# A change to a kernel

A Trainium2 kernel in raw Bass. Each change is traced through the code before it is run; then its result is given, and at the end why.

## The inputs

From the reference program:

~~~python
D_MODEL = 1024
BATCH = 1
SEQ = 2048
DEPTH = 2
GRID_W = 64
CTX_LEN = 256
HEAD_DIM = 64
ROPE_BASE = 10000.0
LN_EPS = 1e-5
A_HEADS = D_MODEL // 256
A_KV_HEADS = A_HEADS // 2
A_GROUP = A_HEADS // A_KV_HEADS
A_WIDTH = A_HEADS * HEAD_DIM
A_KV_WIDTH = A_KV_HEADS * HEAD_DIM
WINDOW = 128
B_HEADS = 3 * D_MODEL // 512
B_QK_DIM = 32
B_V_DIM = 2 * B_QK_DIM
B_QK_WIDTH = B_HEADS * 2 * B_QK_DIM
B_WIDTH = B_HEADS * B_V_DIM
Q_BLOCK = 128
C_HEADS = 3 * D_MODEL // 512
C_WIDTH = C_HEADS * HEAD_DIM
C_GATE_WIDTH = 2 * 2 * C_HEADS
CHUNK = 64
D_MIX = A_WIDTH + B_WIDTH + C_WIDTH
D_IN = 2 * A_WIDTH + 2 * A_KV_WIDTH + 2 * B_QK_WIDTH + 2 * B_WIDTH + 5 * C_WIDTH + C_GATE_WIDTH
ALPHA = (2 * DEPTH) ** 0.25
BETA = (8 * DEPTH) ** -0.25
kernel_name = "hymba_style_diffusion_hybrid_block"
_drawn_inputs = setup_inputs
def setup_inputs(seed: int = 0) -> dict:
    key = jax.random.key(seed)
    ks = jax.random.split(key, 16)
    def nrm(k, shape, s):
        return jax.random.normal(k, shape, jnp.float32) * s
    return {
        "x": nrm(ks[0], (BATCH, SEQ, D_MODEL), 1.0),
        "c": nrm(ks[1], (BATCH, D_MODEL), 1.0),
        "ctx": nrm(ks[2], (BATCH, CTX_LEN, D_MODEL), 1.0),
        "c_ctx": nrm(ks[3], (D_MODEL,), 1.0),
        "w_mod": nrm(ks[4], (DEPTH, D_MODEL, 3 * D_MODEL), 0.5 * D_MODEL ** -0.5),
        "b_mod": nrm(ks[5], (DEPTH, 3 * D_MODEL), 0.02),
        "w_in": nrm(ks[6], (DEPTH, D_MODEL, D_IN), D_MODEL ** -0.5),
        "attn_sink": nrm(ks[7], (DEPTH, A_HEADS), 0.5),
        "diff_lambda": nrm(ks[8], (DEPTH, 4, B_QK_DIM), 0.1),
        "diff_norm_g": 1.0 + nrm(ks[9], (DEPTH, B_V_DIM), 0.02),
        "mlstm_i_bias": nrm(ks[10], (DEPTH, 2, C_HEADS), 0.1),
        "mlstm_f_bias": jnp.linspace(3.0, 6.0, C_HEADS, dtype=jnp.float32) + nrm(ks[11], (DEPTH, 2, C_HEADS), 0.1),
        "mlstm_norm_g": 1.0 + nrm(ks[12], (DEPTH, C_WIDTH), 0.02),
        "w_out": nrm(ks[13], (DEPTH, D_MIX, D_MODEL), BETA * D_MIX ** -0.5),
        "ln_g": 1.0 + nrm(ks[14], (DEPTH, D_MODEL), 0.02),
        "ln_b": nrm(ks[15], (DEPTH, D_MODEL), 0.02),
    }
def setup_inputs(seed=0):
    import zlib
    import numpy as np
    out = dict(_drawn_inputs(seed))
    spreads = {}
    factors = {'ctx': 8.0,
     'c_ctx': 5.493,
     'b_mod': 8.0,
     'attn_sink': 64.0,
     'diff_lambda': 8.0,
     'diff_norm_g': 49.661,
     'mlstm_i_bias': 64.0,
     'mlstm_f_bias': 2.951,
     'mlstm_norm_g': 64.0}
    for name, (base, spread) in spreads.items():
        noise = np.random.default_rng([zlib.crc32(name.encode()), seed]).standard_normal(out[name].shape)
        drawn = base * np.exp(spread * noise) if base else spread * noise
        out[name] = jnp.asarray(drawn.astype(out[name].dtype))
    for name, factor in factors.items():
        out[name] = (out[name] * factor).astype(out[name].dtype)
    return out
~~~

## The kernel

This version passes the check below. Parts that the changes do not touch are left out, as marked.

~~~python
from contextlib import ExitStack
import numpy as np
import concourse.bass as bass
from concourse import mybir
F32 = mybir.dt.float32
BF16 = mybir.dt.bfloat16
ALU = mybir.AluOpType
ACT = mybir.ActivationFunctionType
AX = mybir.AxisListType
P = 128
DM = 1024
KT = DM // P
# ... lines 13 to 17 left out
HD = 64
A_HEADS, A_KV = 4, 2
B_HEADS, B_QK = 6, 32
C_HEADS = 6
# ... lines 22 to 59 left out
def modulation(k, l, names):
    nc, io, d, ps = k.nc, k.io, k.d, k.ps
    with ExitStack() as st:
# ... lines 63 to 67 left out
        w_ld, b_ld, done, added, stored, cols_ld = names["w_ld"], names["b_ld"], names["done"], names["added"], names["stored"], names["cols_ld"]
# ... lines 69 to 103 left out
def natural_project(k, l, hT, s):
    nc, io, d, ps = k.nc, k.io, k.d, k.ps
    with ExitStack() as st:
        sb = k.buffers(st)
        wn = sb("wn", [P, NCH, KT, CW])
        xt = sb("xt", [P, 2, DM])
# ... lines 110 to 113 left out
        w_ld, x_ld, n_st = s["w_ld"], s["x_ld"], s["n_st"]
        turned, h_ready, kept = s["turned"], s["h_ready"], s["kept"]
        prod, evac, v_free, z_free, n_ready = s["prod"], s["evac"], s["v_free"], s["z_free"], s["n_ready"]
# ... lines 117 to 179 left out
        def _(dve):
# ... lines 181 to 190 left out
            def gates(i, u):
# ... lines 192 to 200 left out
                nc.vector.tensor_tensor(nt[:, u, SC:NW], nt[:, u, SC:NW], sz[:, u, :], ALU.mult).then_inc(n_ready, 1)
# ... lines 202 to 217 left out
        def _(act):
            act.sem_inc(v_free, 3)
            def body(i, u):
                base = 12 * i + (6 * u + HEAD)
                act.wait_ge(n_st[u], 32 * i + 16)
                def chunk(c):
                    act.wait_ge(prod, base + (c + 1))
                chunk(0)
                nc.scalar.copy(nt[:, u, VA:SA], ps[:, 2, 0:P])
                nc.scalar.activation(nt[:, u, SA:VB], ps[:, 2, P:CW], ACT.Sigmoid).then_inc(evac, 1)
                chunk(1)
                nc.scalar.copy(nt[:, u, VB:SB], ps[:, 3, 0:CW]).then_inc(v_free, 1)
                chunk(2)
                nc.scalar.activation(nt[:, u, SB:VM], ps[:, 4, 0:CW], ACT.Sigmoid).then_inc(evac, 1)
                chunk(3)
                nc.scalar.copy(nt[:, u, VM:SC], ps[:, 5, 0:CW]).then_inc(v_free, 1)
                chunk(4)
                nc.scalar.activation(nt[:, u, SC:NW], ps[:, 6, 0:CW], ACT.Sigmoid).then_inc(v_free, 1)
                chunk(5)
                nc.scalar.activation(sz[:, u, :], ps[:, 7, 0:CW], ACT.Sigmoid).then_inc(evac, 1)
# ... lines 238 to 241 left out
        def _(pool):
            pool.sem_inc(kept, 2)
            with pool.Fori(0, PAIRS) as i:
                for u in range(2):
                    pool.wait_ge(h_ready, 2 * i + (u + 1))
                    nc.gpsimd.tensor_copy(hT[:, :, bass.ds(i * (2 * P) + u * P, P)], hs[:, u, :, :]).then_inc(kept, 1)
def transposed_project(k, l, hT, s, kinds, first, pairs, out):
# ... lines 249 to 252 left out
    NB = len(TB)
    R = sum(rope) * 4
    with ExitStack() as st:
# ... lines 256 to 264 left out
        w_ld, tab_ld, o_st, prod, evac, rot, rot_free, done, chain = (
            s["w_ld"], s["tab_ld"], s["o_st"], s["prod"], s["evac"], s["rot"], s["rot_free"], s["done"], s["chain"])
        which = 1 if split else 0
        blocks = [(u, b) for u in range(2) for b in range(NB)]
        @block.sync
        def _(sp):
            for u in range(2):
                sp.sem_inc(o_st[u], 16 * parts)
                sp.dma_start(wt[:, u, :, :], io["w_tr"][l, first + u, :, :, :]).then_inc(w_ld[u], 16)
# ... lines 274 to 276 left out
            def store(i, n, u, b):
                sp.wait_ge(done, 2 * NB * i + (n + 3))
                t0, w = TB[b]
                for dst, src in out(i, u, b, t0, w, ob[:, n % 2, :, 0:w]):
                    sp.dma_start(dst, src).then_inc(o_st[n % 2], 16)
            def turn(i, more):
                for n, (u, b) in enumerate(blocks):
                    store(i, n, u, b)
                    if b == NB - 1 and more:
                        sp.wait_ge(prod, 2 * NB * i + NB * (u + 1))
                        sp.dma_start(wt[:, u, :, :], io["w_tr"][l, bass.ds(2 * i + (first + 2 + u), 1), :, :, :]
                                     .rearrange("o p k n -> p (o k) n")).then_inc(w_ld[u], 16)
# ... lines 289 to 292 left out
            for u in range(2):
                sp.wait_ge(o_st[u], 16 * parts * (1 + NB * pairs))
# ... lines 295 to 301 left out
        def _(pe):
            if R:
                pe.wait_ge(tab_ld, 32)
            def body(i):
                r = 0
                for n, (u, b) in enumerate(blocks):
                    if b == 0:
                        pe.wait_ge(w_ld[u], 16 * i + 16)
                    t0, w = TB[b]
                    pe.wait_ge(evac, 2 * NB * i + (n + 1))
                    for j in range(KT):
                        mm = nc.tensor.matmul(ps[:, b, 0:w], wt[:, u, j, :], hT[:, j, t0:t0 + w],
                                              start=(j == 0), stop=(j == KT - 1))
                    mm.then_inc(prod, 1)
                    if rope[u] and b >= 1:
                        pe.wait_ge(evac, 2 * NB * i + (n + NB))
                        pe.wait_ge(rot_free, R * i + (r + 1))
                        nc.tensor.matmul(ps[:, 5 + r % 2, 0:512], perm[:], qs[:, (n - 1) % 2, 0:512],
                                         start=True, stop=True).then_inc(rot, 1)
                        r += 1
            loop(pe, body)
        @block.scalar
        def _(act):
            act.sem_inc(evac, NB)
            def body(i):
                for n, (u, b) in enumerate(blocks):
                    w = TB[b][1]
                    act.wait_ge(prod, 2 * NB * i + (n + 1))
                    act.wait_ge(done, 2 * NB * i + (n + 1))
                    nc.scalar.copy(qs[:, n % 2, 0:w], ps[:, b, 0:w]).then_inc(evac, 1)
            loop(act, body)
        @block.vector
        def _(dve):
            link = Chain(dve, chain)
            steps = 3 * 2 * NB + R
            dve.sem_inc(rot_free, 2)
            dve.sem_inc(done, 2)
            if R:
                dve.wait_ge(tab_ld, 32)
            def body(i):
                link.turn(steps * i)
                r = 0
                for n, (u, b) in enumerate(blocks):
# ... lines 345 to 348 left out
                    dve.wait_ge(o_st[v], 16 * parts * NB * i + 16 * parts * (n // 2 + 1))
                    if rope[u] and b < 4:
                        nc.vector.tensor_tensor(t1[:, v, 0:w], src, tab[:, 0, t0:t0 + w], ALU.mult)
                        dve.wait_ge(rot, R * i + (r + 1))
                        nc.vector.tensor_tensor(t2[:, v, 0:w], ps[:, 5 + r % 2, 0:w], tab[:, 1, t0:t0 + w],
                                                ALU.mult).then_inc(rot_free, 1)
# ... lines 355 to 369 left out
                    last.then_inc(done, 1)
# ... lines 371 to 378 left out
def mlstm_gates(k, l, s, cols, knat, v1):
    nc, io, d, ps = k.nc, k.io, k.d, k.ps
    with ExitStack() as st:
# ... lines 382 to 391 left out
        staged, turned, kept = s["staged"], s["turned"], s["kept"]
        @block.sync
        def _(sp):
# ... lines 395 to 408 left out
            with sp.Fori(0, NT // 2 - 1) as i:
                for u in range(2):
                    sp.wait_ge(turned, 2 * i + (u + 3))
# ... lines 412 to 424 left out
        def _(dve):
# ... lines 426 to 461 left out
            with dve.Fori(0, NT // 2) as i:
                for u in range(2):
                    dve.wait_ge(turned, 2 * i + (u + 1))
                    nc.vector.tensor_copy(turn[:, u, :, :], stat[:, :, bass.ds(i * (2 * P) + u * P, P)]).then_inc(staged, 1)
        @block.scalar
        def _(act):
# ... lines 468 to 476 left out
            act.sem_inc(kept, 2)
            with act.Fori(0, NT // 2) as i:
                for u in range(2):
                    act.wait_ge(turned, 2 * i + (u + 3))
# ... lines 481 to 485 left out
        def _(pe):
            pe.sem_inc(turned, 2)
            with pe.Fori(0, NT // 2) as i:
                for u in range(2):
# ... lines 490 to 496 left out
                    tr.then_inc(turned, 1)
def mlstm_states(k, l, s, cols, knat, v1, states):
    nc, io, d, ps = k.nc, k.io, k.d, k.ps
    with ExitStack() as st:
# ... lines 501 to 504 left out
        d_ld, weighed, prod, stepped = s["d_ld"], s["weighed"], s["prod"], s["stepped"]
        head = [(NT - 2, NT - 1, NT - 1, NT - 2), (NT - 1, NT - 2, 0, NTL - 1)]
        def steps(eng, body):
# ... lines 508 to 520 left out
        def _(pool):
            nc.gpsimd.memset(states[:, NT // 2:NTL, :, :, :], 0.0).then_inc(s["cleared3"], 1)
            def body(n, u, f, b, fn, bn):
                pool.wait_ge(prod, n + 1)
                for way, c in ((0, f), (1, b)):
                    op = nc.gpsimd.tensor_tensor(
                        kw[:, u, way, :, :], knat[:, bass.ds(c, 1), :].rearrange("p o (h e) -> p (o h) e", e=HD),
                        cols[:, bass.ds(c, 1), UPDATE, way * C_HEADS:(way + 1) * C_HEADS].rearrange("p o h -> p (o h)")
                        .unsqueeze(2).to_broadcast([P, C_HEADS, HD]), ALU.mult)
                op.then_inc(weighed, 1)
            steps(pool, body)
        @block.tensor
        def _(pe):
            pe.sem_inc(prod, 2)
            def body(n, u, f, b, fn, bn):
                pe.wait_ge(weighed, n + 1)
                pe.wait_ge(stepped, n + 1)
                for way, c in ((0, f), (1, b)):
                    for p in range(PAIRS_C):
                        mm = nc.tensor.matmul(ps[:, 2 * u + way, p * PV:(p + 1) * PV],
                                              kw[:, u, way, 2 * p:2 * p + 2, :].rearrange("p h e -> p (h e)"),
                                              v1[:, bass.ds(c, 1), 2 * p:2 * p + 2, :].rearrange("p o h e -> p (o h e)"),
                                              start=True, stop=True)
                mm.then_inc(prod, 1)
            steps(pe, body)
        @block.vector
        def _(dve):
            dve.sem_inc(stepped, 1)
# ... lines 549 to 552 left out
            def body(n, u, f, b, fn, bn):
                dve.wait_ge(prod, n + 3)
                dve.wait_ge(stepped, n + 2)
                for way, c, cn in ((0, f, fn), (1, b, bn)):
                    for p in range(PAIRS_C):
                        for h in range(2):
                            half, at = slice(64 * h, 64 * h + 64), slice(h * SV, (h + 1) * SV)
                            state = lambda c: states[half, bass.ds(c, 1), way, p, at].rearrange("p o e -> p (o e)")
                            op = nc.vector.scalar_tensor_tensor(
                                out=state(cn), in0=state(c), scalar=dec[half, way, p, bass.ds(c, 1)],
                                in1=ps[half, 2 * u + way, p * PV + h * SV:p * PV + (h + 1) * SV],
                                op0=ALU.mult, op1=ALU.add)
                op.then_inc(stepped, 1)
            steps(dve, body)
def mlstm_outputs(k, l, s, cols, v1, states):
    nc, io, d, ps = k.nc, k.io, k.d, k.ps
    with ExitStack() as st:
# ... lines 570 to 580 left out
        yt = sb("yt", [P, 2, C_HEADS * HD])
        block = st.enter_context(nc.Block())
        (m_ld, c_ld, y_st, cleared, logits, gated, scored, mixed, intra, inter, inter_free, chain, ready, y_done) = (
            s[n] for n in ("m_ld", "c_ld", "y_st", "cleared2", "logits", "gated", "scored", "mixed", "intra", "inter",
                           "inter_free", "den_steps", "ready", "y_done"))
        LOADS = 5
        @block.sync
        def _(sp):
            sp.dma_start(mask[:], io["causal"]).then_inc(m_ld, 16)
            sp.wait_ge(cleared, 1)
            def load(c, u):
                span = bass.ds(c * P, P)
                pairs = lambda j: d["qkc"][j, :, span].rearrange("(c p) t -> p c t", p=P)
                sp.dma_start(kt[:, u, :, :], pairs(1)).then_inc(c_ld[u], 16)
                sp.dma_start(qt[:, u, :, :], pairs(0)).then_inc(c_ld[u], 16)
                for h in range(2):
                    half = slice(64 * h, 64 * h + 64)
                    sp.dma_start(qd[half, u, :, h, :], pairs(0)[half, :, :]).then_inc(c_ld[u], 16)
                sp.dma_start(ur[:, u, :, :], d["u"][:, span].partition_broadcast(P)).then_inc(c_ld[u], 16)
            def store(c, u):
                sp.wait_ge(y_done, c + (1 + 2))
                sp.dma_start(d["y"][bass.ds(c * P, P), 640:DM], yt[:, u, :]).then_inc(y_st[u], 16)
            for u in range(2):
                sp.sem_inc(y_st[u], 16)
# ... lines 605 to 623 left out
        def _(pe):
# ... lines 625 to 643 left out
            def first():
                score(0, 0, 0)
                incoming(0, 0)
                within(0, 0)
            def body(c, u, i, more):
                if more:
                    score(c + 1, 1 - u, i + u)
                    pe.wait_ge(inter_free, 2 * c + 2)
                    incoming(c + 1, 1 - u)
                    within(c + 1, 1 - u)
# ... lines 654 to 663 left out
        def _(dve):
# ... lines 665 to 675 left out
            def mix(c, u):
                dve.wait_ge(scored, c + 1)
                dve.wait_ge(gated, c + 1)
                for way in range(2):
                    span = slice(way * C_HEADS, (way + 1) * C_HEADS)
                    nc.vector.tensor_tensor(mt[:, span, :].rearrange("p n t -> p (n t)"),
                                            ps[:, 0:2, :].rearrange("p b t -> p (b t)")[:, 0:C_HEADS * P],
                                            gate[:, u, span, :].rearrange("p n t -> p (n t)"), ALU.mult).then_inc(mixed, 1)
            def finish(c, u):
# ... lines 685 to 688 left out
                for way in range(2):
                    lo = way * C_HEADS
                    nc.vector.tensor_tensor(
# ... lines 692 to 694 left out
                        .to_broadcast([P, PAIRS_C, 2, SV]), ALU.mult).then_inc(inter_free, 1)
# ... lines 696 to 707 left out
            def first():
                logit(0, 0, 0)
                mix(0, 0)
            def body(c, u, i, more):
                if more:
                    logit(c + 1, 1 - u, i + u)
                finish(c, u)
                if more:
                    mix(c + 1, 1 - u)
            over_chunks(dve, first, body)
        @block.gpsimd
        def _(pool):
            pool.sem_inc(y_done, 2)
# ... lines 721 to 737 left out
def window(k, l, s):
# ... lines 739 to 741 left out
    with ExitStack() as st:
# ... lines 743 to 755 left out
        yt = sb("yt", [P, 2, A_HEADS * HD])
        block = st.enter_context(nc.Block())
        c_ld, ld, y_st, cleared, scored, maxed, chain, weighed, turned, ev_a, ev_d, summed, o_out, back, y_done = (
# ... lines 759 to 773 left out
        def _(sp):
# ... lines 775 to 779 left out
            def load(n, u, local):
                for g in range(A_KV):
                    sp.dma_start(qt[64 * g:64 * g + 64, u, 2 * g:2 * g + 2, :],
                                 d["qa"][g, :, bass.ds(n * P, P)].rearrange("(h e) t -> e h t", e=HD)).then_inc(ld[u], 16)
                if local:
                    sp.dma_start(kw[:, u, :], d["ka"][:, bass.ds(n * P, 3 * WIN)]).then_inc(ld[u], 16)
                    sp.dma_start(vw[:, u, :, :], d["va"][bass.ds(n * P, 3 * WIN), :].rearrange("(c p) v -> p c v", p=P)
                                 ).then_inc(ld[u], 16)
            def store(n, u):
                sp.wait_ge(y_done, n + 1)
                sp.dma_start(d["y"][bass.ds(n * P, P), 0:A_HEADS * HD], yt[:, u, :]).then_inc(y_st[u], 16)
            for u in range(2):
                sp.sem_inc(y_st[u], 16)
                load(u, u, True)
            def turn(i, local):
                for u in range(2):
                    sp.wait_ge(summed, 4 * i + (2 * u + 4))
# ... lines 797 to 806 left out
        def _(pe):
            pe.sem_inc(summed, 2)
            pe.sem_inc(turned, 2)
# ... lines 810 to 822 left out
            def turn(n, g, nk, more=None):
# ... lines 824 to 826 left out
                for t in range(nk):
                    bank, at = banks(nk)[t]
                    if t == 4 and more is not None:
                        pe.wait_ge(y_done, more)
# ... lines 831 to 833 left out
                tr.then_inc(turned, 1)
            def values(n, u, g, nk):
# ... lines 836 to 843 left out
                mm.then_inc(summed, 1)
# ... lines 845 to 849 left out
            def body(n, u, i, nk, mask, before):
                pe.wait_ge(ld[u], 64 * i + (64 if nk == 5 else 32))
                score(n, u, 0, nk, mask)
                if before:
                    pnk = 2 if (nk == 2 and u == 1) else 5
                    turn(n - 1, 1, pnk)
                    values(n - 1, 1 - u, 1, pnk)
                score(n, u, 1, nk, mask)
                if before:
                    turn_back(n - 1)
                turn(n, 0, nk, n if before else None)
                values(n, u, 0, nk)
# ... lines 862 to 867 left out
        def _(act):
            act.sem_inc(ev_a, 1)
            act.sem_inc(weighed, 2)
            def weigh(n, u, h, nk):
                act.wait_ge(maxed, 4 * n + (h + 2))
                act.wait_ge(turned, 2 * n + (h // 2 + 1))
# ... lines 874 to 878 left out
            def move(n, g, nk):
                act.wait_ge(turned, 2 * n + (g + 3))
                act.wait_ge(summed, 2 * n + (g + 1))
# ... lines 882 to 886 left out
            def body(n, u, i, nk, mask, before):
                weigh(n, u, 0, nk)
                weigh(n, u, 1, nk)
                if before:
                    move(n - 1, 1, 2 if (nk == 2 and u == 1) else 5)
                weigh(n, u, 2, nk)
                weigh(n, u, 3, nk)
                move(n, 0, nk)
            blocks(act, body, lambda n, nk: move(n - 1, 1, nk))
        @block.vector
        def _(dve):
# ... lines 898 to 902 left out
            nc.vector.tensor_scalar(nsink[:], sink[:], -1.0, None, ALU.mult).then_inc(maxed, 1)
            dve.wait_ge(maxed, 1)
            dve.sem_inc(ev_d, 1)
            dve.sem_inc(o_out, 1)
            def most(n, u, h, nk):
# ... lines 908 to 910 left out
                nc.vector.tensor_scalar(nm[:, u, h:h + 1], mx[:, u, h:h + 1], -SCALE, nsink[:, h:h + 1],
                                        ALU.mult, ALU.min).then_inc(maxed, 1)
            def move(n, g, nk):
                dve.wait_ge(turned, 2 * n + (g + 3))
                dve.wait_ge(summed, 2 * n + (g + 1))
# ... lines 916 to 919 left out
            def take_sums(n):
                dve.wait_ge(summed, 2 * n + 4)
                dve.wait_ge(back, n) if not isinstance(n, int) or n > 0 else None
                nc.vector.tensor_copy(ot[:], ps[:, 7, 0:2 * P]).then_inc(o_out, 1)
            def finish(n, u, turn_of):
# ... lines 925 to 929 left out
                nc.vector.tensor_tensor(
# ... lines 931 to 933 left out
                    ALU.mult).then_inc(y_done, 1)
            def body(n, u, i, nk, mask, before):
                link.turn(6 * n - 2 if before else 0)
                most(n, u, 0, nk)
                most(n, u, 1, nk)
                if before:
                    move(n - 1, 1, 2 if (nk == 2 and u == 1) else 5)
                    take_sums(n - 1)
                most(n, u, 2, nk)
                most(n, u, 3, nk)
                if before:
                    finish(n - 1, 1 - u, 16 * i + 16 * u)
                move(n, 0, nk)
# ... lines 947 to 953 left out
GB = 2
# ... lines 955 to 962 left out
def stack_loads(sp, sem, d, dst_q, dst_k, h, m, q_span, k_span):
    rows = bass.ds(h * (2 * B_QK) + m * B_QK, B_QK)
# ... lines 965 to 971 left out
def lambdas(k, l, s, nlam):
    nc, io = k.nc, k.io
    with ExitStack() as st:
        sb = k.buffers(st)
        lv, pv, e, li = sb("lv", [P, 4, B_QK]), sb("pv", [P, 2, B_QK]), sb("e", [P, 2]), sb("li", [P, 1])
        ld, steps, exps = s["lam_ld"], s["lam_steps"], s["lam_exps"]
        block = st.enter_context(nc.Block())
        @block.sync
        def _(sp):
            sp.dma_start(lv[:], io["diff_lambda"][l, :, :].partition_broadcast(P)).then_inc(ld, 16)
            sp.dma_start(li[:], io["lam_init"][l, 0:1].partition_broadcast(P)).then_inc(ld, 16)
        @block.vector
        def _(dve):
            link = Chain(dve, steps)
            dve.wait_ge(ld, 32)
# ... lines 987 to 993 left out
        def _(act):
            act.wait_ge(steps, 2)
            nc.scalar.activation(e[:], e[:], ACT.Exp).then_inc(exps, 1)
def differential(k, l, s, nlam):
    nc, io, d, ps = k.nc, k.io, k.d, k.ps
    SCALE = B_QK ** -0.5
    with ExitStack() as st:
# ... lines 1001 to 1012 left out
        yt = sb("yt", [P, 2, GB, HD])
        block = st.enter_context(nc.Block())
        s_ld, v_ld, y_st = s["s_ld"], s["v_ld"], s["y_st"]
        v_ready, cleared, scored, maxed, chain, weighed, mixed, turned, ev_a, ev_d, half_summed, summed, o_out, back, y_done = (
# ... lines 1017 to 1043 left out
        def _(sp):
# ... lines 1045 to 1052 left out
            def store(h, w, g, slot):
                sp.wait_ge(y_done, w + 1)
                sp.dma_start(d["y"][bass.ds(g * GQ, GQ), bass.ds(h * HD + 256, HD)].rearrange("(b p) e -> p b e", p=P),
                             yt[:, slot, :, :]).then_inc(y_st[slot], 16)
            for slot in range(2):
                sp.sem_inc(y_st[slot], 16)
                values(0, slot)
            stacks(0, 0)
            for half in range(2):
                sp.wait_ge(v_ld[half], 16)
                sp.sem_inc(v_ready[half], NG)
            sp.wait_ge(s_ld, 16 * STACK_LOADS)
            stacks(1, 1)
            for h in range(B_HEADS):
                more = h + 1 < B_HEADS
# ... lines 1068 to 1074 left out
                if more:
                    sp.wait_ge(summed, NG * (h + 1))
                    values(h + 1, 1)
                    for half in range(2):
                        sp.wait_ge(v_ld[half], 16 * (h + 2))
                        sp.sem_inc(v_ready[half], NG)
# ... lines 1081 to 1087 left out
        def _(pe):
# ... lines 1089 to 1099 left out
            def turn(n, v, pieces):
                for j in pieces:
# ... lines 1102 to 1112 left out
                    tr.then_inc(turned, 1)
            def values(w, slot, part):
# ... lines 1115 to 1127 left out
                if part == 3:
                    mm.then_inc(summed, 1)
# ... lines 1130 to 1164 left out
        def _(act):
            act.sem_inc(weighed, EX)
            act.sem_inc(ev_a, 1)
            def weigh(n, v, m, old):
                act.wait_ge(maxed, 2 * n + (m + 1))
                for e, (lo, hi, banks) in enumerate(EXP_PARTS):
                    if m == 0 and e == EX - 1 and old:
                        act.wait_ge(turned, 5 * (n - 2) + 5)
                    nc.scalar.activation(pr[:, v, m, lo:hi], row[:, lo:hi], ACT.Exp, bias=nm[:, v, m:m + 1],
                                         scale=SCALE, accum_out=sums[:, v, m, e:e + 1]).then_inc(weighed, 1)
            def move(n, at, j):
                t0, nt = PIECES[j]
                act.wait_ge(turned, 5 * n + (j + 1))
                nc.scalar.copy(pt[:, at // 2, t0:t0 + nt, (at % 2) * P:(at % 2 + 1) * P],
                               ps[:, 5 + j % 2, 0:nt * P].rearrange("p (t q) -> p t q", q=P)).then_inc(ev_a, 1)
            def body(h, hs, g, w, at):
                for b in at.blocks:
                    n, v = UB * w + b, b % 2
                    old, last = at.block(b - 2), at.block(b - 1)
                    if old:
                        move(n - 2, (b - 2) % UB, 2)
                    if not at.tail:
                        weigh(n, v, 0, old)
                    if old:
                        move(n - 2, (b - 2) % UB, 3)
                    if last:
                        if b % 2 == 1 and at.group(b // 2 - 2):
                            act.wait_ge(summed, 2 * w + (b // 2 - 1))
                        move(n - 1, (b - 1) % UB, 0)
                    if not at.tail:
                        weigh(n, v, 1, old)
                    if last:
                        move(n - 1, (b - 1) % UB, 1)
            turns(act, body)
        @block.vector
        def _(dve):
            link = Chain(dve, chain)
            for counter in (ev_d, o_out, back):
                dve.sem_inc(counter, 1)
# ... lines 1204 to 1206 left out
            def most(n, v, m):
# ... lines 1208 to 1214 left out
                nc.vector.tensor_scalar(nm[:, v, m:m + 1], mx[:, m, 2:3], mx[:, m, 3:4], -SCALE,
                                        ALU.max, ALU.mult).then_inc(maxed, 1)
# ... lines 1217 to 1223 left out
            def mix(v, lo, hi):
                nc.vector.scalar_tensor_tensor(out=pr[:, v, 0, lo:hi], in0=pr[:, v, 1, lo:hi], scalar=cc[:, v, :],
                                               in1=pr[:, v, 0, lo:hi], op0=ALU.mult, op1=ALU.add).then_inc(mixed, 1)
            def move(n, at):
                t0, nt = PIECES[4]
                dve.wait_ge(turned, 5 * n + 5)
                nc.vector.tensor_copy(pt[:, at // 2, t0:t0 + nt, (at % 2) * P:(at % 2 + 1) * P],
                                      ps[:, 5, 0:nt * P].rearrange("p (t q) -> p t q", q=P)).then_inc(ev_d, 1)
            def take_sums(w):
                dve.wait_ge(summed, w + 1)
                dve.wait_ge(back, w + 1)
                nc.vector.tensor_copy(ot[0:HD, :], ps[0:HD, 7, 0:GQ]).then_inc(o_out, 1)
            def finish(w, slot, stored, r):
                dve.wait_ge(back, w + 2)
                dve.wait_ge(y_st[slot], stored)
                nc.vector.tensor_tensor(yt[:, slot, :, :], ps[:, 5, 256:512].rearrange("p (b e) -> p b e", e=P)[:, :, 0:HD],
                                        recent[:, r:r + GB].unsqueeze(2).to_broadcast([P, GB, HD]), ALU.mult).then_inc(y_done, 1)
# ... lines 1241 to 1270 left out
def differential_context(k, l, s, nlam):
    nc, io, d, ps = k.nc, k.io, k.d, k.ps
    SCALE = B_QK ** -0.5
    QB = CTX // P
    with ExitStack() as st:
# ... lines 1276 to 1284 left out
        yt = sb("yt", [P, QB, B_HEADS, HD])
        block = st.enter_context(nc.Block())
        s_ld, y_st, cleared, scored, chain, weighed, turned, summed, back = (
# ... lines 1288 to 1296 left out
        def _(sp):
            def load(h, u):
                for m in range(2):
                    stack_loads(sp, s_ld[u], d, lambda m, a: qst[:, u, m, a, :], lambda m, a: kst[:, u, m, a, :], h, m, ctx, ctx)
                sp.dma_start(vt[:, u, :, :], d["nat"][SEQ:TOK, bass.ds(h * HD + VB, HD)].rearrange("(c p) v -> p c v", p=P)
                             ).then_inc(s_ld[u], 16)
            for u in range(2):
                load(u, u)
            with sp.Fori(0, B_HEADS // 2 - 1) as i:
                for u in range(2):
                    sp.wait_ge(summed, 2 * i + (u + 1))
                    load(2 * i + (u + 2), u)
            sp.wait_ge(chain, STEPS * B_HEADS)
            sp.dma_start(d["y"][ctx, 256:640].rearrange("(b p) e -> p b e", p=P),
                         yt[:].rearrange("p b h e -> p b (h e)")).then_inc(y_st, 16)
            sp.wait_ge(y_st, 16)
        @block.tensor
        def _(pe):
            pe.wait_ge(cleared, 1)
            def body(h, u, i):
                pe.wait_ge(s_ld[u], 16 * LOADS * i + 16 * LOADS)
                for b in range(QB):
                    for m in range(2):
                        for a in range(2):
                            mm = nc.tensor.matmul(ps[:, b, m * CTX:(m + 1) * CTX], qst[:, u, m, a, b * P:(b + 1) * P],
                                                  kst[:, u, m, a, :], start=(a == 0), stop=(a == 1))
                mm.then_inc(scored, 1)
                pe.wait_ge(chain, STEPS * h + 6)
                for t in range(QB):
                    for b in range(QB):
                        tr = nc.tensor.transpose(ps[:, 2, (2 * t + b) * P:(2 * t + b + 1) * P],
                                                 pr[:, b, 0, t * P:(t + 1) * P], k.ident[:])
                tr.then_inc(turned, 1)
                pe.wait_ge(chain, STEPS * h + 7)
                for t in range(QB):
                    mm = nc.tensor.matmul(ps[0:HD, 3, 0:CTX], vt[:, u, t, :], pt[:, t, :], start=(t == 0), stop=(t == QB - 1))
                mm.then_inc(summed, 1)
                pe.wait_ge(chain, STEPS * h + 8)
                for b in range(QB):
                    tr = nc.tensor.transpose(ps[:, 4, b * P:(b + 1) * P], ot[:, b * P:(b + 1) * P], k.ident[:])
                tr.then_inc(back, 1)
# ... lines 1338 to 1340 left out
            def body(h, u, i):
                act.wait_ge(chain, STEPS * h + 2)
                for b in range(QB):
                    for m in range(2):
                        nc.scalar.activation(pr[:, b, m, :], ps[:, b, m * CTX:(m + 1) * CTX], ACT.Exp,
                                             bias=nm[:, b, m:m + 1], scale=SCALE,
                                             accum_out=sums[:, b, m:m + 1]).then_inc(weighed, 1)
            heads(act, body)
        @block.vector
        def _(dve):
            link = Chain(dve, chain)
            nc.vector.memset(ot[:], 0.0).then_inc(cleared, 1)
            def body(h, u, i):
# ... lines 1354 to 1356 left out
                link(nc.vector.tensor_scalar(nm[:], mx[:], -SCALE, None, ALU.mult))
                dve.wait_ge(weighed, 4 * h + 4)
                link(nc.vector.reciprocal(rl[:], sums[:]))
                for b in range(QB):
                    op = nc.vector.scalar_tensor_tensor(out=cc[:, b, :], in0=sums[:, b, 0:1], scalar=nlam[:],
                                                        in1=rl[:, b, 1:2], op0=ALU.mult, op1=ALU.mult)
                link(op)
                for b in range(QB):
                    link(nc.vector.scalar_tensor_tensor(out=pr[:, b, 0, :], in0=pr[:, b, 1, :], scalar=cc[:, b, :],
                                                        in1=pr[:, b, 0, :], op0=ALU.mult, op1=ALU.add))
                dve.wait_ge(turned, h + 1)
                link(nc.vector.tensor_copy(pt[:].rearrange("p t q -> p (t q)"), ps[:, 2, :]))
                dve.wait_ge(summed, h + 1)
                link(nc.vector.tensor_copy(ot[0:HD, :], ps[0:HD, 3, 0:CTX]))
                dve.wait_ge(back, h + 1)
                link(nc.vector.tensor_tensor(yt[:, :, bass.ds(h, 1), :].rearrange("p b o e -> p b (o e)"),
                                             ps[:, 4, 0:CTX].rearrange("p (b t) -> p b t", b=QB)[:, :, 0:HD],
                                             rl[:, :, 0:1].to_broadcast([P, QB, HD]), ALU.mult))
                assert link.n == STEPS
            heads(dve, body)
def output(k, l, s):
    nc, io, d, ps = k.nc, k.io, k.d, k.ps
    NH = B_HEADS + C_HEADS
    A = A_HEADS * HD
    W = 512
    with ExitStack() as st:
        sb = k.buffers(st)
        wo = sb("wo", [P, KT, DM])
        gn = sb("gn", [P, NH, HD])
        keep = sb("keep", [P, 1])
        gate = sb("gate", [P, 2, DM])
        lng, lnb = sb("lng", [P, DM]), sb("lnb", [P, DM])
        xt, yt, gt = (sb(n, [P, 2, DM]) for n in ("xt", "yt", "gt"))
        sq = sb("sq", [P, 2, NH, HD])
        ss, sr, rr = (sb(n, [P, 2, NH]) for n in ("ss", "sr", "rr"))
        yT = sb("yT", [P, 2, KT, P])
        res = sb("res", [P, 2, DM])
        ot = sb("ot", [P, 2, DM])
# ... lines 1395 to 1405 stand in the diff
                for u in range(2):
                    body(2 * i + u, u, i, 0, True)
            for u in range(2):
                body(NTL - 2 + u, u, PAIRS - 2, 0, True)
            for u in range(2):
# ... lines 1411 to 1419 stand in the diff
            def store(t, u, latent):
                sp.wait_ge(done, t + 3)
                sp.dma_start(d["x"][bass.ds(t * P, P), :], ot[:, u, :]).then_inc(o_st[u], 16)
                if latent:
                    sp.dma_start(k.out[bass.ds(t * P, P), :], ot[:, u, :]).then_inc(o_st[u], 16)
# ... lines 1425 to 1430 stand in the diff
            sp.dma_start(keep[:], io["lam_keep"][l, 0:1].partition_broadcast(P)).then_inc(w_ld, 16)
            for r in range(2):
                sp.dma_start(gate[:, r, :], d["mod"][r, 2 * DM:].partition_broadcast(P)).then_inc(w_ld, 16)
            sp.dma_start(lng[:], io["ln_g"][l, :].partition_broadcast(P)).then_inc(w_ld, 16)
            sp.dma_start(lnb[:], io["ln_b"][l, :].partition_broadcast(P)).then_inc(w_ld, 16)
# ... lines 1436 to 1444 stand in the diff
                store(NTL + u, u, False)
            for u in range(2):
                sp.wait_ge(o_st[u], 32 + 32 * (PAIRS - 1) + 16)
        @block.tensor
        def _(pe):
            pe.sem_inc(turned, 1)
            def turn(t, u):
                pe.wait_ge(ready, t + 1)
                pe.wait_ge(moved, t + 1)
                for j in range(KT):
                    tr = nc.tensor.transpose(ps[:, j // 4, (j % 4) * P:(j % 4 + 1) * P], yt[:, u, j * P:(j + 1) * P], k.ident[:])
                tr.then_inc(turned, 1)
            def product(t, u):
                pe.wait_ge(moved, t + 2)
                pe.wait_ge(taken, t + 1)
                for n in range(DM // W):
                    for j in range(KT):
                        mm = nc.tensor.matmul(ps[:, 2 + 2 * u + n, :], yT[:, u, j, :], wo[:, j, n * W:(n + 1) * W],
                                              start=(j == 0), stop=(j == KT - 1))
                mm.then_inc(prod, 1)
            def first():
                turn(0, 0)
                pe.wait_ge(w_ld, 16 * (B_HEADS + 7))
            def body(t, u, i, r, more):
                if more:
                    turn(t + 1, 1 - u)
                product(t, u)
            tiles(pe, first, body)
# ... lines 1473 to 1502 stand in the diff
                for n in range(2):
                    op = nc.scalar.copy(yT[:, u, 4 * n:4 * n + 4, :].rearrange("p k t -> p (k t)"), ps[:, n, :])
                op.then_inc(moved, 1)
            def after(t, u):
                act.wait_ge(s["varied"], t + 1)
# ... lines 1508 to 1522 stand in the diff
                link(nc.vector.reduce_sum(ss[:, u, :], sq[:, u, :, :], AX.X))
                nc.vector.tensor_scalar(ss[:, u, :], ss[:, u, :], 1.0 / HD, EPS, ALU.mult, ALU.add).then_inc(s["summed"], 1)
                dve.wait_ge(roots, t + 1)
# ... lines 1526 to 1535 stand in the diff
                link(nc.vector.scalar_tensor_tensor(out=res[:, u, :], in0=xt[:, u, :], scalar=ALPHA, in1=res[:, u, :],
                                                    op0=ALU.mult, op1=ALU.add))
                for n in range(2):
                    op = nc.vector.bn_stats(bn[:, u, n, :], res[:, u, n * W:(n + 1) * W])
                link(op)
                nc.vector.memset(sd[:, u, 1:2], 0.0)
                link(nc.vector.bn_aggr(mv[:, u, :], bn[:, u, :, :].rearrange("p n s -> p (n s)")))
                nc.vector.tensor_scalar(mv[:, u, 1:2], mv[:, u, 1:2], EPS, None, ALU.add).then_inc(s["varied"], 1)
                dve.wait_ge(s["rooted"], t + 1)
                link(nc.vector.reciprocal(sd[:, u, 1:2], sd[:, u, 0:1]))
                nc.vector.tensor_scalar(res[:, u, :], res[:, u, :], mv[:, u, 0:1], sd[:, u, 1:2],
                                        ALU.subtract, ALU.mult).then_inc(centred, 1)
            def first():
                before(0, 0, 0)
                assert link.n == PRE
            def body(t, u, i, r, more):
# ... lines 1552 to 1558 stand in the diff
    on = lambda name: stages is None or name in stages
    if on("c"):
        with ExitStack() as st:
            mlstm(k, l, k.semaphores(st, "mlstm", (
                "cleared", "g_ld", "v_ld", "gate_steps", "gate_exps", "row_st", "staged", "turned", "kept",
                "d_ld", "weighed", "prod", "stepped", "m_ld", "cleared2", "cleared3", "logits", "gated", "scored", "mixed",
                "intra", "inter", "inter_free", "den_steps", "ready", "y_done"), {"k_ld": 2, "c_ld": 2, "y_st": 2}))
    if on("a"):
        with ExitStack() as st:
            window(k, l, k.semaphores(st, "window", (
                "c_ld", "cleared", "scored", "maxed", "chain", "weighed", "turned", "ev_a", "ev_d", "summed", "o_out",
                "back", "y_done"), {"ld": 2, "y_st": 2}))
    if on("b"):
        with ExitStack() as st:
            nlam = st.enter_context(k.nc.sbuf_tensor("nlam", [P, 1], F32))
            s = k.semaphores(st, "diff", (
                "lam_ld", "lam_steps", "lam_exps", "s_ld", "cleared", "scored", "maxed",
                "chain", "weighed", "mixed", "turned", "ev_a", "ev_d", "half_summed", "summed", "o_out", "back", "y_done", "xy_st",
                "x_cleared", "x_scored", "x_chain", "x_weighed", "x_turned", "x_summed", "x_back"), {"v_ready": 2, "v_ld": 2, "y_st": 2, "xs_ld": 2})
            lambdas(k, l, s, nlam)
            differential(k, l, s, nlam)
            differential_context(k, l, s, nlam)
# ... lines 1581 to 1588 stand in the diff
    keep[32:64, P - 1::P] = 0.0
    t = np.arange(P)
    causal = np.stack([np.where(t[:, None] <= t[None], 0.0, NEG), np.where(t[:, None] >= t[None], 0.0, NEG)], 1)
    q, j = np.arange(P)[:, None], np.arange(3 * WIN)[None]
    near = np.abs(j - WIN - q) <= WIN
    window = np.stack([near & (j >= WIN), near, near & (j < 2 * WIN)], 1)
    lam = np.array([[0.8 - 0.6 * np.exp(-0.3 * n)] for n in range(DEPTH)])
    return {"lam_init": lam.astype(np.float32), "lam_keep": (1.0 - lam).astype(np.float32),
            "window": np.where(window, 0.0, NEG).astype(np.float32), "keep": keep, "causal": causal.astype(np.float32)}
def setup(k):
    nc, io, d = k.nc, k.io, k.d
    with ExitStack() as st:
# ... lines 1601 to 1629 left out
def program(nc, io, out, d, stages):
    with ExitStack() as stack:
# ... lines 1632 to 1638 left out
        with nc.Fori(0, DEPTH if stages is None or "2" in stages else 1) as l:
            with ExitStack() as st:
                modulation(k, l, k.semaphores(st, "mod", ("b_ld", "done", "added", "stored", "cols_ld"), {"w_ld": 3}))
            with nc.sbuf_tensor("hT", [P, KT, TOK], F32) as hT:
                with ExitStack() as st:
                    natural_project(k, l, hT, k.semaphores(
                        st, "nat", ("turned", "h_ready", "kept", "prod", "evac", "v_free", "z_free", "n_ready"),
                        {"w_ld": NCH, "x_ld": 2, "n_st": 2}))
# ... lines 1647 to 1650 left out
                tb = lambda i, u, b, t0, w, ob: [
                    (d["qkb"][u, part, bass.ds(i * P, P), t0:t0 + w], ob[:, part, :]) for part in range(3)]
                tc = lambda i, u, b, t0, w, ob: [(d["qkc"][u, bass.ds(i * P, P), t0:t0 + w], ob[:, 0, :])]
                for kinds, first, pairs, out_of in ((("rope_a", "rope_a"), 0, 1, ta), (("rope_a", 1.0), 2, 1, tk),
                                                    (("rope_b", "rope_b"), 4, 3, tb), ((HD ** -0.5, 1.0), 10, 3, tc)):
                    with ExitStack() as st:
                        transposed_project(k, l, hT, k.semaphores(
                            st, "tr", ("tab_ld", "prod", "evac", "rot", "rot_free", "done", "chain"),
                            {"w_ld": 2, "o_st": 2}), kinds, first, pairs, out_of)
# ... lines 1660 to 1683 left out
def lay_out(inputs):
# ... lines 1685 to 1691 left out
    tiles = [third(qa, 0), third(qa, 1), ka, gate]
    for q, kk in ((qb, kb), (qm, km)):
        for n in range(3):
            tiles += [third(q, n), third(kk, n)]
    tr = np.stack(tiles, 1).reshape(DEPTH, TILES, KT, P, P).transpose(0, 1, 3, 2, 4)
# ... lines 1697 to 1719 left out
~~~

## The check

Each version is built for the chip and then run in the instruction-level simulator with its race detector on. The run must end, and the outputs must be finite and agree with the reference within bounds. A version can fail by a data race, a semaphore race, a deadlock, NaN or inf, wrong values, a read of memory that it has not written, or a refusal by the build. The simulator fills memory that was never written with NaN and refuses most reads of bytes that still belong to an earlier tile.

## Change 1, to the kernel above

~~~diff
--- before.py
+++ after.py
@@ -1395,11 +1395,11 @@
         bn = sb("bn", [P, 2, 2, 6])
         mv, sd = sb("mv", [P, 2, 2]), sb("sd", [P, 2, 2])
         block = st.enter_context(nc.Block())
-        w_ld, ld, o_st, squared, steps, roots, gains, ready, turned, moved, prod, taken, centred, done = (
-            s[n] for n in ("w_ld", "ld", "o_st", "squared", "steps", "roots", "gains", "ready", "turned", "moved",
+        w_ld, ld, x_ld, o_st, squared, steps, roots, ready, turned, moved, prod, taken, centred, done = (
+            s[n] for n in ("w_ld", "ld", "x_ld", "o_st", "squared", "steps", "roots", "ready", "turned", "moved",
                            "prod", "taken", "centred", "done"))
         PAIRS = NT // 2
-        PRE, POST = 3, 5
+        PRE, POST = 4, 5
         def tiles(eng, first, body):
             first()
             with eng.Fori(0, NTL // 2 - 1) as i:
@@ -1411,9 +1411,10 @@
                 body(NTL + u, u, PAIRS - 1, 1, u == 0)
         @block.sync
         def _(sp):
+            def load_x(t, u):
+                sp.dma_start(xt[:, u, :], d["x"][bass.ds(t * P, P), :]).then_inc(x_ld[u], 16)
             def load(t, u):
                 rows = bass.ds(t * P, P)
-                sp.dma_start(xt[:, u, :], d["x"][rows, :]).then_inc(ld[u], 16)
                 sp.dma_start(yt[:, u, :], d["y"][rows, :]).then_inc(ld[u], 16)
                 for lo, hi, src in ((0, A, SA), (A, A + 384, SB), (A + 384, DM, SC)):
                     sp.dma_start(gt[:, u, lo:hi], d["nat"][rows, src:src + hi - lo]).then_inc(ld[u], 16)
@@ -1425,6 +1426,7 @@
             for u in range(2):
                 sp.sem_inc(o_st[u], 32)
                 load(u, u)
+                load_x(u, u)
             for h in range(B_HEADS):
                 sp.dma_start(gn[:, h, :], io["diff_norm_g"][l, :].partition_broadcast(P)).then_inc(w_ld, 16)
             sp.dma_start(gn[:, B_HEADS:, :].rearrange("p h e -> p (h e)"), io["mlstm_norm_g"][l, :].partition_broadcast(P)).then_inc(w_ld, 16)
@@ -1436,9 +1438,12 @@
             sp.dma_start(wo[:], io["w_out"][l, :, :, :]).then_inc(w_ld, 16)
             def turn(i, more):
                 for u in range(2):
+                    if more:
+                        sp.wait_ge(turned, 2 * i + (u + 2))
+                        load(2 * i + (u + 2), u)
+                        sp.wait_ge(s["varied"], 2 * i + (u + 1))
+                        load_x(2 * i + (u + 2), u)
                     store(2 * i + u, u, True)
-                    if more:
-                        load(2 * i + (u + 2), u)
             with sp.Fori(0, PAIRS - 1) as i:
                 turn(i, True)
             for u in range(2):
@@ -1473,30 +1478,19 @@
         @block.gpsimd
         def _(pool):
             pool.sem_inc(done, 2)
-            def before(t, u, i):
-                pool.wait_ge(ld[u], 80 * i + 80)
-                y = yt[:, u, A:].rearrange("p (h e) -> p h e", e=HD)
-                nc.gpsimd.tensor_tensor(sq[:, u, :, :], y, y, ALU.mult).then_inc(squared, 1)
-                g = gt[:, u, A:].rearrange("p (h e) -> p h e", e=HD)
-                nc.gpsimd.tensor_tensor(g, g, gn[:], ALU.mult).then_inc(gains, 1)
             def after(t, u, i):
                 pool.wait_ge(centred, t + 1)
                 pool.wait_ge(o_st[u], 32 * i + 32)
                 nc.gpsimd.tensor_tensor(ot[:, u, :], res[:, u, :], lng[:], ALU.mult).then_inc(s["scaled"], 1)
                 pool.wait_ge(s["scaled"], t + 1)
                 nc.gpsimd.tensor_tensor(ot[:, u, :], ot[:, u, :], lnb[:], ALU.add).then_inc(done, 1)
-            def first():
-                pool.wait_ge(s["gn_ready"], 1)
-                before(0, 0, 0)
-            def body(t, u, i, r, more):
-                if more:
-                    before(t + 1, 1 - u, i + u)
-                after(t, u, i)
-            tiles(pool, first, body)
+            tiles(pool, lambda: None, lambda t, u, i, r, more: after(t, u, i))
         @block.scalar
         def _(act):
             act.sem_inc(moved, 1)
-            def before(t, u):
+            def before(t, u, i):
+                act.wait_ge(ld[u], 64 * i + 64)
+                nc.scalar.square(sq[:, u, :, :], yt[:, u, A:].rearrange("p (h e) -> p h e", e=HD)).then_inc(squared, 1)
                 act.wait_ge(s["summed"], t + 1)
                 nc.scalar.sqrt(sr[:, u, :], ss[:, u, :]).then_inc(roots, 1)
                 act.wait_ge(turned, t + 2)
@@ -1508,15 +1502,16 @@
                 nc.scalar.sqrt(sd[:, u, 0:1], mv[:, u, 1:2]).then_inc(s["rooted"], 1)
             def body(t, u, i, r, more):
                 if more:
-                    before(t + 1, 1 - u)
+                    before(t + 1, 1 - u, i + u)
                 after(t, u)
-            tiles(act, lambda: before(0, 0), body)
+            tiles(act, lambda: before(0, 0, 0), body)
         @block.vector
         def _(dve):
             dve.sem_inc(taken, 2)
             dve.wait_ge(w_ld, 16 * (B_HEADS + 7))
             gb = gn[:, 0:B_HEADS, :]
             nc.vector.tensor_scalar(gb, gb, keep[:], None, ALU.mult).then_inc(s["gn_ready"], 1)
+            dve.wait_ge(s["gn_ready"], 1)
             link = Chain(dve, steps)
             def before(t, u, i):
                 dve.wait_ge(squared, t + 1)
@@ -1526,10 +1521,11 @@
                 link(nc.vector.reciprocal(rr[:, u, :], sr[:, u, :]))
                 y = yt[:, u, A:].rearrange("p (h e) -> p h e", e=HD)
                 link(nc.vector.tensor_tensor(y, y, rr[:, u, :].unsqueeze(2).to_broadcast([P, NH, HD]), ALU.mult))
-                dve.wait_ge(gains, t + 1)
+                link(nc.vector.tensor_tensor(y, y, gn[:], ALU.mult))
                 nc.vector.tensor_tensor(yt[:, u, :], yt[:, u, :], gt[:, u, :], ALU.mult).then_inc(ready, 1)
-            def after(t, u, r):
+            def after(t, u, i, r):
                 dve.wait_ge(prod, t + 1)
+                dve.wait_ge(x_ld[u], 16 * i + 16)
                 link(nc.vector.tensor_tensor(res[:, u, :], ps[:, 2 + 2 * u:4 + 2 * u, :].rearrange("p n w -> p (n w)"),
                                              gate[:, r, :], ALU.mult))
                 dve.sem_inc(taken, 1)
@@ -1552,7 +1548,7 @@
                 link.turn(PRE + (PRE + POST) * t if more else PRE * NT + POST * (NT - 1))
                 if more:
                     before(t + 1, 1 - u, i + u)
-                after(t, u, r)
+                after(t, u, i, r)
                 assert link.n == POST + (PRE if more else 0)
             tiles(dve, first, body)
 def later_stages(k, l, stages):
@@ -1581,8 +1577,8 @@
     if on("o"):
         with ExitStack() as st:
             output(k, l, k.semaphores(st, "out", (
-                "w_ld", "squared", "steps", "roots", "gains", "ready", "turned", "moved", "prod", "taken", "centred",
-                "done", "scaled", "gn_ready", "summed", "varied", "rooted"), {"ld": 2, "o_st": 2}))
+                "w_ld", "squared", "steps", "roots", "ready", "turned", "moved", "prod", "taken", "centred",
+                "done", "scaled", "gn_ready", "summed", "varied", "rooted"), {"ld": 2, "x_ld": 2, "o_st": 2}))
 def more_constants():
     keep = np.ones((64, TOK), np.float32)
     keep[0:32, 0::P] = 0.0
~~~

### Trace

1. Hunks in order.
 - Names: `gains` goes, `x_ld` comes (14 targets, 14 names), and `PRE` goes from 3 to 4.
 - Sync: `load_x` is split from `load`, so `ld[u]` takes 4 DMAs (64) and `x_ld[u]` takes 1 (16).
 - Sync turn: `load` and `load_x` move ahead of `store`, behind waits on `turned` and `varied`.
 - Pool: `before` goes, with its waits on `ld[u]` and `gn_ready`. Only `after` stays.
 - Scalar: `before` gains a wait on `ld[u]` and a square into `sq`.
 - Vector: waits on its own `gn_ready`, adds the `gn` multiply, and waits on `x_ld[u]` in `after`.
 - Semaphore list: matches the names.

2. Counts. The `ld[u]` wait is `64 * i + 64`. For tile t+1 the argument `i + u` gives: t=0, u=0, slot 1, i=0, value 64; t=1, u=1, slot 0, i=1, value 128; t=16, u=0, tile 17, slot 1, i=8, value 576 = 9 loads × 64. `x_ld[u]` at tile 17 is 16·8+16 = 144, nine loads. In `before` the chained instructions are reduce_sum, reciprocal, y·rr and y·gn, four as `PRE` says. `after` has five. For t=17, `PRE*NT + POST*(NT-1)` equals PRE + 17·(PRE+POST). The counts agree.

3. Is `gn` ready for the vector read? Vector waits `w_ld` at 16·13 (6 + 1 + 1 + 2 + 2 + 1 loads), scales `gb`, then waits `gn_ready` at 1 before any `before`. The order is sound. The value is also the same: yt·rr·gn·gt instead of yt·rr·(gt·gn), with columns below A untouched by `gn` either way.

4. Pool lost its `gn_ready` wait, which also covered `lng` and `lnb`. Does anything cover them now? `after` waits `centred` at t+1, raised by vector after its own full `w_ld` wait. That covers both buffers.

5. `yt` and `gt` reload. `turned` starts at 1, so `2 * i + (u + 2)` means the transposes of tile t=2i+u are complete. These follow `ready` on the final vector product, which follows the square and the chained multiplies. Both buffers are free. Vector reads `gt` without waiting on `ld`, yet `squared` comes from scalar after all 64 counts, so the load is ordered.

6. `sq[u]`: scalar writes tile t+1 after `ld` for t+1, which was issued after `turned` of tile t-1, which follows the reduce of t-1. Slots 0 and 1 have no predecessor at the first trips. `Square` on ScalarE from SBUF to SBUF fp32 is a supported function in the Trainium skill's ScalarE page.

7. `xt[u]`: the reload waits `varied` at t+1. That increment comes after the chained `scalar_tensor_tensor` that reads `xt`. It is free. The DRAM rows of `d["x"]` loaded (t+2) and stored (t) are disjoint.

8. Could the new waits hang? Sync needs `turned` 2 (tile 0), loads tile 2, needs `varied` 1, then `done` 3, then `turned` 3. Vector reaches `varied` 1 after `before(1)`, whose data was preloaded. In body(1) it needs tile 2, already issued. In body(2) it needs tile 3, issued after `done` 3 from pool's tile 0, which needs only `centred` 1 and `o_st` 32. The last sync trip needs `turned` 17 and `varied` 16, both reachable with tile 16 loaded. There is no cycle.

9. What did the old order of `store` before `load` protect? `store` waits `done` at t+3, meaning pool's `after(t)` has finished reading `res[:, u, :]`. Vector's `after(t+2)` overwrites `res[:, u, :]`, and its only direct waits ahead of the first such write are `prod` and `x_ld[u]`. Before the change, the load of t+2 came after the `done` wait, so the read was ordered ahead of the write through `ld`. Now load(t+2) and load_x(t+2) are both issued before that wait. Does another path remain?

10. Middle trip, t=8: pool reads `res[0]` for tile 6. Sync waits `done` 9 in store(6), then issues load(9). Vector's body(8) has `more` true, so it runs `before(9)` first, waiting `squared` 10, which scalar raises after load(9). Then `after(8)` writes `res[0]`. It is ordered, one tile late. The same holds for t=16: `before(17)` needs load(17), issued at i=7, u=1, after store(14) waited `done` 17, so pool's tile 14 is finished.

11. Last trip, t=17. `body(NTL + u, u, PAIRS - 1, 1, u == 0)` passes `more` false, so no `before(18)` runs. Vector writes `res[:, 1, :]` after `prod` 18 and `x_ld[1]` 144. Sync's final u=1 step is: `turned` 17, load(17), `varied` 16, load_x(17), and only then `done` 18 inside store(15). Thus neither load of tile 17 implies that pool finished tile 15.

12. Do other waits carry it? `prod` 18 needs `moved` 19, `taken` 18 and PE's order. `moved` comes from scalar, which waits `ld`, `summed`, `turned` and `varied`. None of these comes from pool after tile 14. Pool's `scaled` is waited only by pool, and `done` only by sync. So pool's read `nc.gpsimd.tensor_tensor(ot[:, u, :], res[:, u, :], lng[:], ALU.mult)` for tile 15 and vector's write of `res[:, 1, :]` for tile 17 are unordered. All lines of vector's `before`, `after` and `body` are on the page.

13. Remaining users: `ot[u]` is guarded by `o_st[u]`. `mv` and `sd` are exchanged only between vector and scalar, with `varied` and `rooted` intact. PSUM banks 2 to 5 keep the `taken` handshake, and banks 0 and 1 keep `moved`. The `x_ld` increments are one DMA in flight per slot, the next issued after vector's wait through `varied`, so no semaphore race appears.

14. Weighing: all counts, data and progress hold. The one fault is the missing order between pool's read of `res[1]` for tile 15 and vector's write for tile 17. It exists in every layer whatever the actual timing, and a detector that works by order should report it. Since pool would usually be finished by then, values would probably stay right, so the forecast is a data race report in the `output` stage's tail.

Verdict before the run: it fails with a data race (chance of passing: 8 in 100).

### Result

The version failed with a data race.

~~~text
RaceCondition: Single-core race (core 0)
WRITE(res_27) without proper synchronization with prior op READ(res_27) which is Pool instruction #108, but this WRITE is only synchronized with Pool instructions through #107.
Prior Instruction I-12600 :  PL TensorTensor wait:S[out_o_st1_26]>=256 out=[dt.float32@ot_27_set+1024:[[2048, 128], [1, 1024]]] in=[dt.float32@res_27_set+1024:[[2048, 128], [1, 1024]], dt.float32@lng_27_set:[[1024, 128], [1, 1024]]] op=AluOpType.mult  update:S[out_scaled_26]++1
Current Instruction I-12926 : DVE TensorTensor wait:S[out_x_ld1_26]>=144 out=[dt.float32@res_27_set+1024:[[2048, 128], [1, 1024]]] in=[dt.float32@ps_set+2048:[[4096, 128], [1, 1024]], dt.float32@gate_27_set+1024:[[2048, 128], [1, 1024]]] op=AluOpType.mult  update:S[out_steps_26]++1
  Fil
~~~

## Trying a fix

Step 12 found it: Pool #108, waiting `o_st1` at 256, is tile 15's read of `res[:, 1, :]`; the vector write waiting `x_ld1` at 144 is tile 17's. The message is cut. `after` must wait for `done` at t + 1, ordering every tile directly.

~~~diff
--- before.py
+++ after.py
@@ -1527,4 +1527,5 @@
                 dve.wait_ge(prod, t + 1)
                 dve.wait_ge(x_ld[u], 16 * i + 16)
+                dve.wait_ge(done, t + 1)
                 link(nc.vector.tensor_tensor(res[:, u, :], ps[:, 2 + 2 * u:4 + 2 * u, :].rearrange("p n w -> p (n w)"),
                                              gate[:, r, :], ALU.mult))
~~~

`done` starts at 2 and pool's `after(t - 2)` raises it to t + 1, so tiles 0 and 1 pass at once and tile 17 waits for 18, after tile 15's read. Pool needs only `centred` at t - 1 and the store of tile t - 4, both behind earlier vector work, so no cycle forms. Later increments follow the counted ones on pool. `PRE` and `POST` stay. The remaining risk is a fault after the reported write, in the tail. Chance of passing: 91 in 100.

The patched version passed the check.

The run confirms that vector's wait on `done` at t + 1 orders the read of `res` before the write, with `load` and `load_x` still early; the patched version was not run on a chip. It cures the fault. At tile 17 it also waits for tile 15's add, which never reads `res`. The count of Pool's needs, in the try and in step 8, leaves out its add's wait on `scaled`; Pool's own multiply raises it, so no cycle follows. Putting `load_x` back behind `store` would mend it too, giving up that early load.

## Why change 1 failed

The deciding rule: a slot that another engine reads may be overwritten only when some chain of waits, explicit drains and queue order implies that the reader has finished. Before the change two paths gave that order: `store(15)` came before `load(17)`, and Pool's `before(17)`, queued after its `after(15)`, raised `squared` for vector. The Trainium skill's architecture page calls unsynced concurrent access by independent engines a real hazard. On a chip Pool could read overwritten data if it lags.

The trace in hindsight. The forecast of a data race was right. Steps 11 and 12 decided it and hold. Step 10 also holds: at t=8 and t=16 the order arrives through the next tile's load.

The message reports only this race, so the clean findings on `yt`, `xt`, the semaphores and progress rest on the trace and on the patched version, which keeps those lines and passed.

To carry over. When loads move ahead of a store's wait, or work leaves an engine, list every buffer which that wait or that engine's queue order protected indirectly. Then test the last trip, where a guard such as `more` drops the prefetch that carried the order.
